# A change to a kernel

A Trainium2 kernel in raw Bass. Each change is traced through the code before it is run; then its result is given, and at the end why.

## The inputs

From the reference program:

~~~python
D_MODEL = 1024
BATCH = 1
SEQ = 512
DEPTH = 2
CHUNK = 64
N_MIXERS = 2
N_RWKV = (DEPTH + 1) // 2
N_MLSTM = DEPTH // 2
EPS = 1e-6
NEG = -1e30
RW_HEAD = 64
RW_HEADS = D_MODEL // RW_HEAD
LORA_W = 64
LORA_A = 64
LORA_G = 160
RW_SEGS = (D_MODEL, LORA_W, D_MODEL, D_MODEL, LORA_A, LORA_G)
RW_IN = sum(RW_SEGS)
GN_EPS = 64e-5
ML_HEADS = 8
ML_QK = D_MODEL // 2 // ML_HEADS
ML_V = D_MODEL // ML_HEADS
ML_QKW = 2 * ML_HEADS * ML_QK
ML_VW = ML_HEADS * ML_V
ML_IN = ML_QKW + 2 * ML_VW + 2 * ML_HEADS
CONV_W = 4
GATE_CAP = 15.0
D_FF = -(-(8 * D_MODEL) // (3 * 256)) * 256
N_RET_LAYERS = (DEPTH + 1) // 2
N_MLA_LAYERS = DEPTH // 2
ROPE_BASE = 10000.0
NORM_EPS = 1e-6
RET_HEADS = 4
RET_QK_DIM = D_MODEL // RET_HEADS
RET_V_DIM = 2 * RET_QK_DIM
RET_WIDTH = RET_HEADS * RET_V_DIM
RET_CHUNK = 128
MLA_HEADS = 16
MLA_NOPE = 128
MLA_ROPE = 64
MLA_V = 128
Q_LORA = 3 * D_MODEL // 4
KV_LORA = D_MODEL // 4
MLA_WIDTH = MLA_HEADS * MLA_V
Q_BLOCK = 128
PLE_DIM = 256
def setup_inputs(seed=0):
    out = dict(first_inputs(seed))
    for name, value in second_inputs(seed + 1).items():
        if name != "x":
            out[name + "_2"] = value
    return out
def setup_inputs(seed=0):
    import zlib
    import numpy as np
    out = dict(_drawn_inputs(seed))
    spreads = {}
    factors = {'rw_w2': 8.0,
     'rw_a0': 7.294,
     'rw_k_k': 6.302,
     'rw_k_a': 4.843,
     'rw_gn_w': 5.672,
     'rw_gn_b': 7.45,
     'ml_conv_b': 8.0,
     'ml_b_i': 23.401,
     'ml_hn_w': 4.421,
     'post_norm_g_2': 2.753,
     'ret_gn_g_2': 3.352,
     'mla_q_norm_g_2': 5.86,
     'mla_kv_norm_g_2': 3.603}
    for name, (base, spread) in spreads.items():
        noise = np.random.default_rng([zlib.crc32(name.encode()), seed]).standard_normal(out[name].shape)
        drawn = base * np.exp(spread * noise) if base else spread * noise
        out[name] = __import__('jax').numpy.asarray(drawn.astype(out[name].dtype))
    for name, factor in factors.items():
        out[name] = (out[name] * factor).astype(out[name].dtype)
    return out
~~~

## The kernel

This version passes the check below. Parts that the changes do not touch are left out, as marked.

~~~python
from contextlib import ExitStack
import numpy as np
import concourse.bass as bass
from concourse import mybir
F32 = mybir.dt.float32
F32R = mybir.dt.float32r
I32 = mybir.dt.int32
ALU = mybir.AluOpType
ACT = mybir.ActivationFunctionType
AX_X = mybir.AxisListType.X
P = 128
T = 512
D = 1024
KD = D // P
# ... lines 15 to 18 left out
SLOT = 2048
SLOTS = 4
# ... lines 21 to 23 left out
ML_HEADS, ML_QK, ML_V, CONV_W, GATE_CAP = 8, 64, 128, 4, 15.0
RET_HEADS, RET_QK, RET_V = 4, 256, 512
# ... lines 26 to 40 left out
    def __init__(self, sem):
        self.sem, self.n = sem, 0
# ... lines 43 to 60 left out
class Chip:
# ... lines 62 to 64 left out
        self.top = (nc.sbuf_base + 31) // 32 * 32
# ... lines 66 to 72 left out
        ring_offset = self.top
        self.ring_offset = ring_offset
# ... lines 75 to 85 left out
        self.gn_eps = self.keep("gn_eps", [P, 1])
        self.bank = [ctx.enter_context(nc.psum_tensor(f"bank{n}", [P, 512], F32)) for n in range(8)]
# ... lines 88 to 90 left out
        self.phase_done = self.sem("phase_done")
# ... lines 92 to 94 left out
        self.entries, self.phase = {}, -1
# ... lines 96 to 101 left out
    def sem(self, name):
        return self.ctx.enter_context(self.nc.semaphore(name))
    def tally(self, name):
        if name not in self.tallies:
            self.tallies[name] = Tally(self.sem(name))
        return self.tallies[name]
    def begin_phase(self):
        self.top = self.floor
# ... lines 110 to 117 left out
    def keep(self, name, shape, dt=F32):
        size = 1
        for n in shape[1:]:
            size *= n
        self.names += 1
        t = self.nc.alloc_sbuf_tensor_at(f"{name}_{self.names}", shape, dt, offset=self.top)
        self.top += (size * 4 + 31) // 32 * 32
        assert self.top <= self.limit, (name, self.top)
        return t
    def over(self, name, shape, dt, offset):
        self.names += 1
        return self.nc.alloc_sbuf_tensor_at(f"{name}_{self.names}", shape, dt, offset=offset)
# ... lines 130 to 144 left out
    def keep_warm(self, pe, n, bank=7):
# ... lines 146 to 151 left out
    def wait_pair(self, pe, u, i=0):
        pe.wait_ge(self.pair_free[u % 2], 2 * (u // 2) + 4 * i)
    def pair(self, u):
        return self.bank[2 * (u % 2)], self.bank[2 * (u % 2) + 1]
    def wait_tile(self, eng, b, j, i=0):
        eng.wait_ge(self.gemm_done, 2 * b + j + 1 + 8 * i)
    def pe_features(self, pe, b0, u0, n, kt, rhs, before=None, split=None):
# ... lines 159 to 200 left out
    def pe_tokens(self, pe, b0, u0, n, kt, lhs, before=None, split=None, between=None):
# ... lines 202 to 236 left out
    def pe_long(self, pe, b0, u0, tiles, halves, kt, rhs, before=None, split=None):
        per = 2 * halves
        step = 8 // per if per == 4 else 2
        def group(i, r):
            for tile in range(2):
                for half in range(halves):
# ... lines 243 to 251 left out
                    for k in range(kt):
# ... lines 253 to 255 left out
                        ends = kk == 0, kk == halves * kt - 1
# ... lines 257 to 272 left out
class Split:
    def __init__(self, chip, b0, n, offset=None):
        self.c, self.b0, self.prefetched, self.swapped = chip, b0, False, False
        self.high_buf = chip.w_high if offset is None else chip.over("w_high", [P, 2, SLOT], F32R, offset)
        self.rounded, self.rest = (Step(chip, name, n, chip.tally(f"{name}{chip.phase % 2}"))
                                   for name in ("w_rounded", "w_rest"))
# ... lines 279 to 293 left out
    def wait(self, pe, b, i=0):
        pe.wait_ge(self.rest.sem, self.rest.of(self.place(b)) + 4 * i)
# ... lines 296 to 298 left out
class Norm:
    def __init__(self, chip, src, dst, tiles, gain, shift=None, bank=4, rstd=None, squares=None,
# ... lines 301 to 305 left out
        self.gain, self.shift, self.bank = gain, shift, chip.bank[bank]
# ... lines 307 to 325 left out
    def root_and_round(self, act, each=None):
        if not self.rooted:
            act.wait_ge(self.mean_square[0], self.mean_square[1] + 1)
            act.activation(self.rstd[:, :], self.bank[:, :], ACT.Sqrt, bias=self.c.eps[:, :],
                           scale=1.0 / (self.tiles * P)).then_inc(self.root[0], 1)
# ... lines 331 to 353 left out
        sem = self.scaled[0] if self.shift or self.high else self.normed[0]
# ... lines 355 to 372 left out
    def wait(self, eng, k):
        eng.wait_ge(self.normed[0], self.normed[1] + k + 1)
    def wait_high(self, eng, k):
        eng.wait_ge(self.rounded[0], self.rounded[1] + k + 1)
class Step:
    def __init__(self, chip, name, results, tally=None):
        tally = tally or chip.step_tally()
        self.name, self.sem, self.base = name, tally.sem, tally.take(results)
    def of(self, k):
        return self.base + k + 1
class Load:
    def __init__(self, chip):
        tally = chip.load_tally()
        self.sem = tally.sem
        self.landed = tally.take(16) + 16
class Entry:
    def __init__(self, chip, split, b0, norm):
        self.split, self.b0, self.norm = split, b0, norm
        split.prefetched = True
        chip.entries[chip.phase] = self
class Tail:
    def __init__(self, chip, offset, u):
        self.c, self.u, self.phase = chip, u, chip.phase
        self.sq = chip.over("tail_squares", [P, 2, T], F32, offset)
        self.acc = chip.over("tail_sum", [P, T], F32, offset + 8 * T)
        self.cols = chip.over("tail_cols", [P, T // P], F32, offset + 12 * T)
        self.root_table = chip.over("root_table", [P, 1], F32, offset + 12 * T + 32)
        self.rstd = chip.bank[5]
        self.squared, self.added = Step(chip, "tail_squared", KD), Step(chip, "tail_added", KD - 2)
        self.mean, self.root, self.inverse, self.spread = (Step(chip, "tail_" + n, 1)
                                                           for n in ("mean", "root", "inverse", "spread"))
        chip.tail = self
# ... lines 405 to 467 left out
class RawEntry:
    def __init__(self, chip, split, b0, gain, high, low):
        self.split, self.b0, self.gain, self.high, self.low = split, b0, gain, high, low
        self.rounded, self.rest = (Step(chip, name, KD, chip.tally(f"{name}{chip.phase % 2}"))
                                   for name in ("entry_rounded", "entry_rest"))
        split.prefetched = True
        chip.entries[chip.phase] = self
    def parts(self, k):
        return self.high(k), self.low(k)
    def wait(self, pe, k):
        pe.wait_ge(self.rest.sem, self.rest.of(k))
    def wait_high(self, pe, k):
        pe.wait_ge(self.rounded.sem, self.rounded.of(k))
class RawTail:
    def __init__(self, chip, offset, ready, scales):
        self.c, self.ready, self.scales, self.phase = chip, ready, scales, chip.phase
        n = len(scales)
        self.acc = chip.over("tail_sums", [P, n, T], F32, offset)
        self.sq = chip.over("tail_squares", [P, n, 2, T], F32, offset + 4 * n * T)
        self.squared, self.added = Step(chip, "tail_squared", n * KD), Step(chip, "tail_added", n * (KD - 2))
        self.mean = Step(chip, "tail_mean", n)
        chip.tail = self
    def next(self):
        return self.c.entries[self.phase + 1]
    def tile_scalar(self, act, n):
        nxt, S = self.next(), len(self.scales)
        self.ready(act, n)
        act.activation(nxt.high(n), self.c.x[:, n, :], ACT.Copy, scale=nxt.gain(n)).then_inc(nxt.rounded.sem, 1)
        for i, scale in enumerate(self.scales):
            if n >= 3:
                act.wait_ge(self.added.sem, self.added.of(S * (n - 3) + i))
            act.activation(self.sq[:, i, n % 2, :] if n else self.acc[:, i, :], self.c.x[:, n, :], ACT.Square,
                           scale=scale(n)).then_inc(self.squared.sem, 1)
    def tile_vector(self, dve, n):
        nxt, S = self.next(), len(self.scales)
# ... lines 503 to 514 left out
        S = len(self.scales)
# ... lines 516 to 544 left out
KAPPA = float(np.exp(-0.5))
CHUNK = 64
NC_ = T // CHUNK
SEGS = ("r", "k", "v", "w", "a", "g")
MIX_ROW = {"r": 0, "w": 1, "k": 2, "v": 3, "a": 4, "g": 5}
class Rwkv:
    def __init__(self, chip):
        size = 4 * KD * T
        self.r_offset, self.k_offset, self.v_offset = chip.top, chip.top + size, chip.top + 2 * size
        self.cum_offset = chip.top + 3 * size
        self.nkk_offset, self.kb_offset = chip.top + 4 * size, chip.top + 5 * size
        self.all = chip.keep("rw_all", [P, 6, KD, T])
# ... lines 557 to 563 stand in the diff
    a = n // 4
    return pe.matmul(out[head_group(n), cols], chip.k("head_groups")[:, 32 * a:32 * a + 32], products,
                     start=(a == 0), stop=(a == 1))
def spread_heads(chip, pe, out, n, rows):
    g, col = head_group(n), 32 * (n % 4) + 2 * (n // 4)
    for h in range(2):
# ... lines 570 to 575 stand in the diff
    h_offset = chip.top
    hz = chip.keep("h", [P, KD, T + 1])
    xx_offset = chip.top
# ... lines 579 to 581 left out
    om = chip.keep("one_less_mix", [P, 6 * KD])
# ... lines 583 to 588 stand in the diff
    squares = lambda n: tmp[:, n % 6, :]
    product = lambda n: tmp[:, 2 + n % 4, :]
    raw = {"r": f.nkk, "k": f.kb, "w": f.nkk, "a": chip.x, "v": v_mix, "g": f.kb}
# ... lines 592 to 603 left out
    b_wa, b_g, b_l, b_v = (chip.take_blocks(n) for n in (1, 1, 1, 4))
    u_r, u_k, u_wa, u_g, u_l, u_v = (chip.take_groups(n) for n in (4, 4, 1, 1, KD, 4))
# ... lines 606 to 613 left out
    summed, scale, normed = Step(chip, "rw_summed", 8), Step(chip, "rw_scale", 4), Step(chip, "rw_normed", KD)
    part, mixed = Step(chip, "rw_part", 6 * KD), Step(chip, "rw_mixed", 6 * KD)
    x_rounded, x_rest = Step(chip, "rw_mix_rounded", 3 * KD), Step(chip, "rw_mix_rest", 3 * KD)
    first_done, low = Step(chip, "rw_first_done", 4), Step(chip, "rw_low", 2)
    lora = Step(chip, "rw_lora", KD)
# ... lines 619 to 625 stand in the diff
        if n < 4:
# ... lines 627 to 629 left out
    def tensor(pe):
# ... lines 631 to 668 left out
        def first(k, n):
# ... lines 670 to 744 left out
    def scalar(act):
# ... lines 746 to 843 left out
        for n in range(KD):
# ... lines 845 to 848 left out
            if n >= 2:
                act.wait_ge(cum.sem, cum.of(n - 2))
            act.activation(sigma(n), chip.pair(u)[0][:, :], ACT.Sigmoid,
# ... lines 852 to 866 stand in the diff
        dve.tensor_scalar(om[:, :], chip.v("mix"), -1.0, 1.0, ALU.mult, ALU.add).then_inc(one_less.sem, 1)
        dve.wait_ge(one_less.sem, one_less.of(1))
        def scale_pair(i):
# ... lines 870 to 875 left out
            dve.scalar_tensor_tensor(out=chip.mod[:, cols], in0=chip.mod[:, cols], scalar=1.0,
                                     in1=chip.v("ada_b")[:, cols], op0=ALU.add, op1=ALU.add).then_inc(scale.sem, 1)
# ... lines 878 to 926 left out
        dve.wait_ge(kk_root.sem, kk_root.of(0))
# ... lines 928 to 934 stand in the diff
        for half in range(2):
# ... lines 936 to 942 stand in the diff
                                     in1=f.k[:, n, :], op0=ALU.mult, op1=ALU.mult).then_inc(bonus.sem, 1)
        for n in range(KD):
# ... lines 945 to 950 stand in the diff
                bonus_tile(3)
                dve.wait_ge(bsum.sem, bsum.of(0))
            evicted(dve, u_l + n, 1)
            dve.tensor_scalar(product(n), f.kb[:, n, :], 1.0, chip.v("k_a")[:, n:n + 1], ALU.subtract, ALU.mult)\
               .then_inc(chain.sem, 1)
            dve.wait_ge(chain.sem, chain.of(3 * n))
            dve.scalar_tensor_tensor(out=f.kb[:, n, :], in0=f.nkk[:, n, :], scalar=-1.0, in1=f.kb[:, n, :],
                                     op0=ALU.mult, op1=ALU.mult).then_inc(chain.sem, 1)
            dve.scalar_tensor_tensor(out=f.k[:, n, :], in0=product(n), scalar=1.0, in1=f.k[:, n, :],
                                     op0=ALU.add, op1=ALU.mult).then_inc(chain.sem, 1)
# ... lines 961 to 966 stand in the diff
# ... lines 967 to 973 left out
    def sync(sp, phase):
# ... lines 975 to 979 left out
        for n in range(2):
            sp.dma_start(w_first[:, n, :], chip.io["first"][n]).then_inc(w_in[n].sem, 16)
        for i in range(4):
            chip.load(sp, b_sh + i)
            sp.dma_start(scales[i // 2][:, i % 2, :], chip.io["first"][2 + i]).then_inc(scale_in[i].sem, 16)
# ... lines 985 to 996 stand in the diff
def rwkv_chunks(chip):
    f = chip.rwkv
    nc = chip.nc
    NS = 2 * (NC_ // 2)
    half_pairs = KD // 2
    low_top = chip.top
    chip.top = chip.x_offset
    SC = [chip.keep("scores_0", [P, 2, NC_, 3 * CHUNK])]
    BK = [chip.keep("keys", [P, NC_, 2 * CHUNK])]
    assert chip.top <= chip.x_offset + KD * T * 4
    chip.top = low_top
    SC.append(chip.keep("scores_1", [P, 2, NC_, 3 * CHUNK]))
    UV = [chip.keep(f"u_v_{n}", [P, NC_, 2, CHUNK]) for n in range(2)]
    slots = [chip.ring_offset + 4 * SLOT * n for n in range(SLOTS)]
# ... lines 1011 to 1024 stand in the diff
    prod_, half = chip.keep("block_product", [64, 512]), chip.keep("block_half", [64, 8, 8])
# ... lines 1026 to 1037 stand in the diff
    level = per("level", 4)
    solved, flipped = per("solved", 18), per("flipped", 1)
# ... lines 1040 to 1046 stand in the diff
    wu_mm, u_out, w_out = per("wu_mm", 2), per("u_out", 4), per("w_out", 2)
    no_mm, n_out, o_out = per("no_mm", 2), per("n_out", 1), per("o_out", 1)
    gr_mm, g_out, r_add = per("gr_mm", 2), per("g_out", 2), per("r_add", 2)
    US = 2 * (NC_ - 1)
    gs_mm, os_mm = per("state_mm", 1, US - 2), per("state_out_mm", 1, US)
# ... lines 1052 to 1057 left out
    gate_mm, spread_mm, bonus = per("gate_mm", 1), per("bonus_spread", 1), per("bonus", 1)
# ... lines 1059 to 1074 left out
    def systems(buf, p):
        return buf[:, p, :].rearrange("p (s n) -> p s n", n=CHUNK)
    def chunk(c):
        return slice(c * CHUNK, (c + 1) * CHUNK)
# ... lines 1079 to 1085 stand in the diff
        return 7 if p == 1 else 5
    def outer_at(p):
        return {KD - 2: 4, KD - 1: 0}.get(p, 6)
# ... lines 1089 to 1096 left out
    def scores_of(p, par):
        return SC[p % 3][rows(par), :, par:NC_:2, :].rearrange("p h c n -> p (h c) n")
# ... lines 1099 to 1104 stand in the diff
                c = 4 * part + n
                for h in range(2):
                    mm = pe.matmul(chip.bank[first_bank(p) + 2 * part + h][:, n * P:(n + 1) * P]
                                   .rearrange("p (a t) -> p a t", a=2), keys_of(p)[rows(h), c, :], f.all[rows(h), 0:5:4, p, chunk(c)], start=True, stop=True)
                    if n == 3:
                        mm.then_inc(s_mm.sem, 1)
# ... lines 1111 to 1118 left out
        def keys(p):
# ... lines 1120 to 1206 left out
        def all_scores(n):
            keyed.wait(pe, n)
            scores(n, 0)
            scores(n, 1)
# ... lines 1211 to 1224 left out
        def second_x(q):
            x1_out.wait(pe, q)
            level.wait(pe, q, 3)
            both(0, lambda k, par, h, c: pe.matmul(
                to(k, par, h, c), systems(f.kb, q)[rows(par), system(h, c), :], X1[rows(par), system(h, c), :],
                start=True, stop=True), t2_mm)
        def second_y(q):
            t2_out.wait(pe, q)
            y1_out.wait(pe, q)
# ... lines 1234 to 1241 stand in the diff
        bk_out.wait(pe, 0)
        new_rows(1)
        r_out.wait(pe, 1)
        all_scores(2)
# ... lines 1246 to 1306 left out
        for c in range(1, NC_):
# ... lines 1308 to 1338 left out
            if c == NC_ - 2:
                gated.wait(pe, 6)
                f.sq_done.wait(pe, 3)
                for n in range(6):
# ... lines 1343 to 1358 stand in the diff
            act.activation(f.cum[:, n, :], chip.bank[gate_at(n) + 1][:, :], ACT.Copy, scale=chip.v("gn_w")[:, n:n + 1])\
               .then_inc(gate_out.sem, 1)
        def gate_bias(n):
            bonus.wait(act, n)
# ... lines 1363 to 1371 left out
        def results_out(o):
            no_mm.wait(act, o, 0)
            act.activation(systems(f.k, o), bank(new_at(o), CHUNK), ACT.Copy).then_inc(n_out.sem, 1)
            no_mm.wait(act, o, 1)
            act.activation(systems(f.nkk, o), bank(new_at(o) + 1, CHUNK), ACT.Copy).then_inc(o_out.sem, 1)
# ... lines 1377 to 1389 left out
        def rows_and_values_out(n):
# ... lines 1391 to 1400 left out
            act.activation(V[64:P, 2:NC_:2, :, :], v_[64:P, 0:3, :, :], ACT.Copy).then_inc(v_out.sem, 1)
            act.activation(V[64:P, 0, :, :], v_[64:P, 3, :, :], ACT.Copy).then_inc(v_out.sem, 1)
        def new_rows_out(n):
            r_mm.wait(act, n)
            act.activation(systems(f.k, n), bank(rows_bank(n), CHUNK), ACT.Copy).then_inc(r_out.sem, 1)
# ... lines 1406 to 1413 left out
        def flip(p):
            solved.wait(act, p)
            if p >= 2:
                inv_out[0][0].wait(act, p - 2)
# ... lines 1418 to 1434 stand in the diff
        flip(1)
        t2_out_of(0)
        new_rows_out(2)
        for p in range(2, KD):
# ... lines 1439 to 1448 left out
            if p == 2:
# ... lines 1450 to 1456 stand in the diff
# ... lines 1457 to 1483 left out
        for c in range(1, NC_):
# ... lines 1485 to 1499 left out
            if c < NC_ - 1:
                gate_copy(c + 1)
                gate_bias(c + 1)
# ... lines 1503 to 1527 stand in the diff
        product8 = prod_[:, 0:128].rearrange("p (b i j) -> p b i j", b=2, i=8)
        product = prod_[:, :].rearrange("p (i j k) -> p i j k", i=8, j=8)
        def solve_blocks(p):
            y_blocks = blocks(sub[:, p % 2, 1, :])
# ... lines 1532 to 1536 left out
            elif p == 0:
                dve.wait_ge(diagonal.sem, diagonal.of(0))
# ... lines 1539 to 1572 left out
            rows_done[0] += count
        def merge(q, mm, out, dst, old, at_):
            mm.wait(dve, q)
            dve.tensor_tensor(dst, bank(at_, CHUNK), old, ALU.add).then_inc(out.sem, 1)
        def mask(n, only=None):
            if n >= 3:
                gr_mm.wait(dve, n - 3)
                no_mm.wait(dve, n - 3)
            if n == 2:
                bk_mm.wait(dve, 1)
            for part in range(2) if only is None else (only,):
                for h in range(2):
                    s_mm.wait(dve, n, 2 * part + h)
                    dve.tensor_tensor(SC[n % 3][:, h, 4 * part:4 * part + 4, CHUNK:3 * CHUNK],
                                      bank(first_bank(n) + 2 * part + h, P),
                                      chip.k("causal").unsqueeze(1).to_broadcast([P, 4, P]), ALU.mult)\
                       .then_inc(masked.sem, 1)
        def bonus_tile(n):
            spread_mm.wait(dve, n)
            av_mm.wait(dve, n)
            dve.tensor_tensor(f.v[:, n, :], chip.bank[gate_at(n)][:, :], f.v[:, n, :], ALU.mult).then_inc(bonus.sem, 1)
# ... lines 1594 to 1606 left out
        def merge_y(q):
            if q:
                wu_mm.wait(dve, q - 1)
            merge(q, y1_mm, y1_out, Y1[:, :, :], XY[q % 2][:, 1, :, :], 1)
        def merges(q):
            merge_x(q)
            merge_y(q)
# ... lines 1614 to 1634 stand in the diff
        merges(1)
        take_rows(2)
        for p in range(3, KD):
            n, q, o = p + 1, p - 1, p - 2
# ... lines 1639 to 1645 stand in the diff
            if A:
                mask(n)
# ... lines 1648 to 1709 left out
        collect_late(NC_ - 2)
        ada_sum.wait(dve, 2 * KD - 1)
# ... lines 1712 to 1717 stand in the diff
                masked.wait(pool, 2, 0)
# ... lines 1719 to 1732 left out
        for g in range(2):
            pool.tensor_copy(f.r[:, half_pairs * g:half_pairs * (g + 1), chunk(0)],
                             f.nkk[:, half_pairs * g:half_pairs * (g + 1), chunk(0)]).then_inc(summed.sem, 1)
        y2_mm.wait(pool, KD - 1)
        for c in range(1, NC_ - 1):
            for g in range(2):
                u = 2 * c + g
                here = slice(half_pairs * g, half_pairs * (g + 1))
# ... lines 1741 to 1745 left out
    def collect(pool, u):
# ... lines 1747 to 1749 left out
        pool.tensor_tensor(r, r, f.nkk[:, half_pairs * g:half_pairs * (g + 1), chunk(c)], ALU.add)\
# ... lines 1751 to 1761 stand in the diff
                if t >= 2:
# ... lines 1763 to 1765 left out
        def send_lower(p):
            masked.wait(sp, p)
# ... lines 1768 to 1779 left out
        def send_inverse(p, which=(0, 1)):
            for n in which:
                (flipped, solved)[n].wait(sp, p)
# ... lines 1783 to 1789 stand in the diff
                                 sub[32 * par:32 * par + 32, p % 2, n, 0:256].rearrange("s (i j) -> s i j", j=16))\
                      .then_inc(inv_out[n][par].sem, 16)
        def fetch_inverse(p, n):
            if p >= 2:
                (x1_out, y1_out)[n].wait(sp, p - 2)
            for par in range(2):
                inv_out[n][par].wait(sp, p)
                sp.dma_start(XY[p % 2][rows(par), n, :, :],
                             xy_dram[par, n, :, 0:CHUNK, :].rearrange("s r t -> r s t")).then_inc(inv_in[n].sem, 16)
# ... lines 1799 to 1840 left out
    diagonal = Step(chip, "ch_diagonal", 1)
    return tensor, scalar, vector, gpsimd, sync
def rwkv_output(chip):
    chip.limit = SBUF - 8 * SLOT
# ... lines 1845 to 1960 left out
    chip.floor = chip.base_floor
# ... lines 1962 to 1973 left out
class Seven:
    A11, S1, S2, A12, S3, S4, A22 = range(7)
    QUARTER = KD // 2
    def __init__(self, chip, blocks, behind, lower, s1, s2, s4, extra, moving, banks):
        self.c, self.blocks, self.behind, self.lower = chip, blocks, behind, lower
        self.s1, self.s2, self.s4, self.extra, self.moving, self.banks = s1, s2, s4, extra, moving, banks
        n = len(blocks)
        self.done, self.seeded = Step(chip, "seven_done", 5 * n), Step(chip, "seven_seeded", 3 * n)
        self.summed, self.joined = Step(chip, "seven_summed", 4 * n), Step(chip, "seven_joined", 2 * n)
        self.rounded, self.rest = Step(chip, "seven_rounded", 7 * n), Step(chip, "seven_rest", 7 * n)
# ... lines 1984 to 2078 left out
        w_high, w_low, bank = self.high_place(d, i), self.place(d, i, 1), self.bank(d, name)
# ... lines 2080 to 2111 left out
class Forms:
    def __init__(self, chip, raw, shift, high, low, freed):
        self.c, self.raw, self.shift, self.freed = chip, raw, shift, freed
        offset = chip.top
        self.own_low = chip.keep("forms_low", [P, 3, KD // 2, HALF], F32R)
        self.own_raw = chip.over("forms", [P, 3, KD // 2, HALF], F32, offset)
        self.own_high = chip.keep("forms_high", [P, 3, KD // 2, HALF], F32R)
        self.h_high, self.h_low = high, low
        self.made, self.rounded, self.rest = (Step(chip, "forms_" + n, 4) for n in ("made", "rounded", "rest"))
# ... lines 2121 to 2185 left out
    for part in FF_UNITS:
# ... lines 2187 to 2197 left out
    first = Split(chip, b0, 2)
# ... lines 2199 to 2223 left out
    here = [chip.tally(f"ada_here{s}") for s in range(2)]
# ... lines 2225 to 2251 left out
        for p, part in enumerate(FF_UNITS):
# ... lines 2253 to 2304 left out
        for p, part in enumerate(FF_UNITS):
# ... lines 2306 to 2429 left out
        for p, part in enumerate(FF_UNITS):
# ... lines 2431 to 2559 left out
    li, bsum, ee, mm_, mt = (rows[0:H, n, :] for n in range(5))
# ... lines 2561 to 2566 left out
    here = [chip.tally(f"ada_here{s}") for s in range(2)]
# ... lines 2568 to 2575 left out
    b_v, u_v = chip.take_blocks(4), chip.take_groups(4)
# ... lines 2577 to 2586 left out
    s_mm, wt = Step(chip, "ml_s_mm", 3 * H), Step(chip, "ml_weight", 3 * H)
# ... lines 2588 to 2760 left out
        act.activation(lf, lf, ACT.Exp, scale=-GATE_CAP).then_inc(gate.sem, 1)
# ... lines 2762 to 2931 left out
        def mask(hd):
            pool.wait_ge(bc_ready.sem, bc_ready.of(hd))
            if hd >= 2:
                pool.wait_ge(ex.sem, ex.of(7 * (hd - 2) + 3))
            pool.affine_select(out=dg[:, hd % 2, :].rearrange("p (a t) -> p a t", a=ST),
                               in_=m_all[:, hd, :].rearrange("p (a t) -> p a t", a=ST), compare_op=ALU.is_ge,
                               fill=1e30, base=0, pattern=[[0, ST], [1, P]], channel_multiplier=-1)\
                .then_inc(dgm.sem, 1)
# ... lines 2940 to 3002 left out
    def __init__(self, chip, column, tables_first=False):
        self.chip, self.column = chip, column
        if not tables_first:
            self.ang, self.turns = chip.keep("angle", [P, T]), chip.keep("turns", [P, T])
        self.pos = chip.over("positions", [P, T], I32, chip.top)
        self.cos, self.sin = chip.keep("cos", [P, T]), chip.keep("sin", [P, T])
        if tables_first:
            self.ang, self.turns = chip.keep("angle", [P, T]), chip.keep("turns", [P, T])
        self.pos_ready = Load(chip)
        self.reduced = Step(chip, "rope_reduced", 8)
        self.sines = Step(chip, "rope_sines", 3)
        self.ready = Step(chip, "rope_ready", 1)
# ... lines 3015 to 3037 left out
        for q, part in enumerate((TWO_PI_1, TWO_PI_2, TWO_PI_3)):
# ... lines 3039 to 3046 left out
    def wait(self, eng):
        eng.wait_ge(self.ready.sem, self.ready.of(0))
class Post:
    def __init__(self, chip, y, split, b0, u0):
        self.y, self.split, self.b0, self.u0 = y, split, b0, u0
        chip.post, self.chip, self.phase = self, chip, chip.phase
    def next(self):
        return self.chip.entries[self.phase + 1]
def retention(chip):
    ST, RH = T // P, RET_HEADS
# ... lines 3057 to 3081 left out
    before = chip.tail
# ... lines 3083 to 3088 left out
    both, roots, inverse = Step(chip, "ret_both", 1), Step(chip, "ret_in_root", 2), Step(chip, "ret_inverse", 2)
# ... lines 3090 to 3097 left out
    s_mm, wt = Step(chip, "ret_scores", RH * ST), Step(chip, "ret_weight", RH * ST)
# ... lines 3099 to 3124 left out
        def scores(hd):
            pe.wait_ge(qk_rest.sem, qk_rest.of(4 * hd + 3))
            if hd:
                pe.wait_ge(scaled.sem, scaled.of(hd * VT - 1))
            for i in range(ST):
                out = chip.bank[4 + i][:, i * P:T]
                for a in range(2):
                    pe.matmul(out, k_high[:, a, tok(i)], q_high[:, a, i * P:T], start=(a == 0), stop=False)
                    pe.matmul(out, k_high[:, a, tok(i)], q_low[:, a, i * P:T], start=False, stop=False)
                    mm = pe.matmul(out, k_low[:, a, tok(i)], q_high[:, a, i * P:T], start=False, stop=(a == 1))
                mm.then_inc(s_mm.sem, 1)
# ... lines 3136 to 3431 left out
        chip.entries[chip.phase] = self
        split.prefetched = split.swapped = True
    def tensor(self, pe):
        chip = self.c
# ... lines 3436 to 3455 left out
        chip, a = self.c, self.a
# ... lines 3457 to 3522 left out
    def wait(self, pe, k):
        pe.wait_ge(self.rest.sem, self.rest.of(k))
# ... lines 3525 to 3531 left out
    chip.top = chip.base_floor + 4 * 6 * KD * T
# ... lines 3533 to 3542 left out
        tail, chip.out_ready = None, added
# ... lines 3544 to 3608 left out
    chip.top = chip.base_floor + 7 * 4 * KD * T
# ... lines 3610 to 3619 left out
    before = chip.tail
# ... lines 3621 to 3643 left out
    s_mm = Step(chip, "mla_scores", H * ST)
    masked, top = (Step(chip, "mla_" + n, H * ST) for n in ("masked", "max"))
# ... lines 3646 to 3657 left out
    def row(j, first=0, last=None):
# ... lines 3659 to 3665 left out
        chip.pe_features(pe, b_r, u_r, 1, KD, h_parts, split=split)
        chip.pe_features(pe, b_g, u_g, 4, KD, h_parts, split=split)
# ... lines 3668 to 3698 left out
            def scores(hd):
                a = hd % 4
                for j in range(ST):
                    if hd:
                        pe.wait_ge(ex.sem, ex.of((hd - 1) * ST + j))
                    out, keys = chip.bank[4 + j][:, 0:(j + 1) * P], slice(0, (j + 1) * P)
                    pe.matmul(out, qn_high[:, a, tok(j)], kn_high[:, a, keys], start=True, stop=False)
                    pe.matmul(out, qn_high[:, a, tok(j)], kn_low[:, a, keys], start=False, stop=False)
                    pe.matmul(out, qn_low[:, a, tok(j)], kn_high[:, a, keys], start=False, stop=False)
                    pe.matmul(out, qr[:, a, tok(j)], kr_high[:, keys], start=False, stop=False)
                    pe.matmul(out, qr[:, a, tok(j)], kr_low[:, keys], start=False, stop=True).then_inc(s_mm.sem, 1)
# ... lines 3710 to 3997 left out
        chip = Chip(nc, ctx, io)
        const_ready = chip.sem("const_ready")
        phase_done, out_done = chip.phase_done, chip.sem("out_done")
        programs, syncs = [], []
        for phase in phases:
# ... lines 4003 to 4097 left out
    both = weight_blocks(w[:, :2 * P], KD, P), weight_blocks(w[:, FF:FF + 2 * P], KD, P)
# ... lines 4099 to 4102 left out
    for part, n in zip(FF_UNITS, FF_PARTS):
# ... lines 4104 to 4197 left out
def kernel(**inputs):
# ... lines 4199 to 4215 left out
    io = {name: nc.dram_tensor(f"in_{name}", a.shape, mybir.dt.from_np(a.dtype), kind="ExternalInput").ap()
          for name, a in arrays.items()}
    io["y"] = nc.dram_tensor("out_y", (D, T), F32, kind="ExternalOutput").ap()
# ... lines 4219 to 4221 left out
~~~

## The check

Each version is built for the chip and then run in the instruction-level simulator with its race detector on. The run must end, and the outputs must be finite and agree with the reference within bounds. A version can fail by a data race, a semaphore race, a deadlock, NaN or inf, wrong values, a read of memory that it has not written, or a refusal by the build. The simulator fills memory that was never written with NaN and refuses most reads of bytes that still belong to an earlier tile.

## Change 1, to the kernel above

~~~diff
--- before.py
+++ after.py
@@ -557,7 +557,11 @@
         self.r, self.k, self.v, self.cum, self.nkk, self.kb = (self.all[:, n, :, :] for n in range(6))
         self.bsum = chip.keep("rw_bsum", [P, T])
         self.sgl = chip.keep("rw_sgl", [P, 2, T])
+        self.ends = chip.keep("chunk_decay", [P, KD, NC_])
         chip.floor = chip.top
+        self.grown, self.kept = PerPair(chip, "grown", 2, named=True), PerPair(chip, "kept", 1, named=True)
+        self.keyed, self.s_mm = PerPair(chip, "keyed", 4, named=True), PerPair(chip, "s_mm", 4, named=True)
+        self.zeros_out = PerPair(chip, "zeros_out", 64, 1, named=True)
 def head_group(n):
     return slice(32 * (n % 4), 32 * (n % 4) + 32)
 def sum_heads(chip, pe, out, n, products, cols=slice(0, T)):
@@ -570,6 +574,27 @@
         mm = pe.matmul(out[h * HEAD:(h + 1) * HEAD, :], chip.ident[g, col + h:col + h + 1].to_broadcast([32, HEAD]),
                        rows[g, :], start=True, stop=True)
     return mm
+def pair_chunks(buf, p):
+    return buf[:, p, :].rearrange("p (s n) -> p s n", n=CHUNK)
+def grow(f, act, p):
+    cum = pair_chunks(f.cum, p)
+    if p:
+        f.keyed.wait(act, p - 1)
+        f.kept.wait(act, p - 1)
+    act.activation(f.e[:, :, 1:CHUNK + 1], cum, ACT.Exp, scale=-KAPPA).then_inc(f.grown.sem, 1)
+    act.activation(f.en[:, :, :], cum, ACT.Exp, scale=KAPPA).then_inc(f.grown.sem, 1)
+    f.grown.wait(act, p, 0)
+    act.activation(f.ends[:, p, :], f.e[:, :, CHUNK], ACT.Copy).then_inc(f.kept.sem, 1)
+def key(f, dve, p, keys, keys_free):
+    f.grown.wait(dve, p)
+    a, r = pair_chunks(f.nkk, p), pair_chunks(f.r, p)
+    dve.tensor_tensor(a, a, f.e[:, :, 0:CHUNK], ALU.mult).then_inc(f.keyed.sem, 1)
+    dve.tensor_tensor(r, r, f.e[:, :, 1:CHUNK + 1], ALU.mult).then_inc(f.keyed.sem, 1)
+    keys_free()
+    two = keys[:, :, :].rearrange("p (c a) n -> p c (a n)", a=2).rearrange("p c (a n) -> p c a n", n=CHUNK)
+    for here, old in ((two[:, :, 0:4:3, :], f.kb), (two[:, :, 1:3, :], f.k)):
+        dve.tensor_tensor(here, pair_chunks(old, p).rearrange("p (c a) n -> p c a n", a=2),
+                          f.en[:, :, :].rearrange("p (c a) n -> p c a n", a=2), ALU.mult).then_inc(f.keyed.sem, 1)
 def rwkv_project(chip):
     chip.limit = SBUF
     f = chip.rwkv = Rwkv(chip)
@@ -583,6 +608,13 @@
     c_col = chip.keep("c_col", [P, KD])
     exp_table = chip.keep("exp_table", [P, 1])
     rstd_cols = chip.keep("rstd_cols", [P, T // P])
+    f.e_offset = xx_offset + 4 * KD * T
+    f.e = chip.over("decay", [P, NC_, CHUNK + 1], F32, f.e_offset)
+    f.en = chip.over("growth", [P, NC_, CHUNK], F32, f.e_offset + 4 * NC_ * (CHUNK + 1))
+    zero = chip.over("zero", [P, 260], F32, f.e_offset + 4 * NC_ * (2 * CHUNK + 1))
+    slots_2 = chip.ring_offset + 4 * SLOT * 2
+    f.first_keys = [chip.over("keys", [P, NC_, 2 * CHUNK], F32, slots_2 + n * 24 * NC_ * CHUNK) for n in range(2)]
+    f.xy_dram = chip.nc.dram_tensor("scratch_inverse", (2, 2, 8, CHUNK + 1, CHUNK), F32, kind="Internal").ap()
     h, shifted = lambda k: hz[:, k, 1:T + 1], lambda k: hz[:, k, 0:T]
     rn, sigma = tmp[:, 0, :], lambda n: tmp[:, n % 2, :]
     rstd, total = chip.bank[4][:, :], v_mix[:, 0, :]
@@ -619,7 +651,8 @@
     kk_sq, kk_sum, kk_root = Step(chip, "rw_kk_sq", KD), Step(chip, "rw_kk_sum", 2), Step(chip, "rw_kk_root", 1)
     kk_inverse, kk_spread, kk = Step(chip, "rw_kk_inverse", 2), Step(chip, "rw_kk_spread", KD), Step(chip, "rw_kk", KD)
     chain, bonus = Step(chip, "rw_key_chain", 3 * KD), Step(chip, "rw_bonus", KD)
-    cum, bsum, bcopy = Step(chip, "rw_cumsum", KD), Step(chip, "rw_bsum", 2), Step(chip, "rw_bsum_copied", 1)
+    cum, bsum = Step(chip, "rw_cumsum", KD), Step(chip, "rw_bsum", 2)
+    first, zeroed = Step(chip, "rw_first", 1), Step(chip, "rw_zeroed", 1)
     def evicted(eng, u, n):
         eng.wait_ge(chip.pair_free[u % 2], 2 * (u // 2) + n + 1)
     def r_done(eng, n):
@@ -852,15 +885,16 @@
                            bias=chip.v("w0")[:, n:n + 1]).then_inc(chip.pair_free[u % 2], 1)
             act.activation(f.kb[:, n, :], chip.pair(u)[1][:, :], ACT.Sigmoid,
                            bias=chip.v("a0")[:, n:n + 1]).then_inc(chip.pair_free[u % 2], 1)
+        act.wait_ge(cum.sem, cum.of(KD - 1))
+        grow(f, act, 0)
         for n in range(KD):
             chip.wait_tile(act, b_v + n // 2, n % 2)
             u = u_v + n // 2
             act.activation(f.v[:, n, :], chip.pair(u)[n % 2][:, :], ACT.Copy).then_inc(chip.pair_free[u % 2], 1)
             if n == 1 or n == 3:
                 split_v.high(act, b_v + 2 + n // 2)
-        act.activation(exp_table[:, :], chip.gn_eps[:, :], ACT.Exp)
-        act.wait_ge(bsum.sem, bsum.of(1))
-        act.activation(f.bsum[:, :], chip.bank[4][:, :], ACT.Copy).then_inc(bcopy.sem, 1)
+            if n == 6:
+                grow(f, act, 1)
     def vector(dve):
         dve.memset(hz[:, :, 0:1], 0.0).then_inc(one_less.sem, 1)
         dve.wait_ge(vec_in.sem, vec_in.landed)
@@ -928,7 +962,7 @@
         dve.tensor_scalar(rn, rn, 1e-12, -1.0, ALU.max, ALU.mult).then_inc(kk_inverse.sem, 1)
         dve.wait_ge(kk_inverse.sem, kk_inverse.of(0))
         dve.reciprocal(rn, rn).then_inc(kk_inverse.sem, 1)
-        def key(n):
+        def unit_key(n):
             dve.wait_ge(kk_spread.sem, kk_spread.of(n))
             dve.scalar_tensor_tensor(out=f.nkk[:, n, :], in0=f.k[:, n, :], scalar=chip.v("k_k")[:, n:n + 1],
                                      in1=chip.bank[4 + n % 4][:, :], op0=ALU.mult, op1=ALU.mult).then_inc(kk.sem, 1)
@@ -936,7 +970,7 @@
             for n in range(4 * half, 4 * half + 4):
                 rest("v", n)
             for n in range(4 * half, 4 * half + 4):
-                key(n)
+                unit_key(n)
         def bonus_tile(n):
             dve.wait_ge(chain.sem, chain.of(3 * n + 2))
             dve.scalar_tensor_tensor(out=product(n), in0=f.r[:, n, :], scalar=chip.v("r_k")[:, n:n + 1],
@@ -945,6 +979,9 @@
             evicted(dve, u_l + n, 0)
             dve.tensor_tensor_scan(f.cum[:, n, :], chip.k("chunk_keep"), sigma(n), 0.0, ALU.mult, ALU.add)\
                .then_inc(cum.sem, 1)
+        dve.wait_ge(cum.sem, cum.of(KD - 1))
+        dve.memset(f.e[:, :, 0:1], 1.0).then_inc(first.sem, 1)
+        dve.memset(zero[:, :], 0.0).then_inc(zeroed.sem, 1)
         dve.wait_ge(kk.sem, kk.of(KD - 1))
         for n in range(KD):
             if n == 4:
@@ -961,6 +998,11 @@
             if n % 4:
                 bonus_tile(n - 1)
         bonus_tile(KD - 1)
+        dve.wait_ge(first.sem, first.of(0))
+        dve.wait_ge(chain.sem, chain.of(3 * KD - 1))
+        dve.wait_ge(bonus.sem, bonus.of(KD - 1))
+        for n in range(2):
+            key(f, dve, n, f.first_keys[n], lambda: chip.wait_tile(dve, b_v + 1 + n, 1))
     def gpsimd(pool):
         for n in range(2):
             pool.wait_ge(first_rounded.sem, first_rounded.of(n))
@@ -985,12 +1027,18 @@
         sp.dma_start(chip.const[:, :], chip.io["const"]).then_inc(const_in.sem, 16)
         for b in range(b_r, chip_end):
             chip.load(sp, b)
+        sp.wait_ge(zeroed.sem, zeroed.of(0))
+        wide = f.xy_dram.rearrange("a x s r t -> (a x s r t)").rearrange("(p n) -> p n", p=P)
+        for n in range(4):
+            sp.dma_start(wide[:, n * 260:(n + 1) * 260], zero[:, :]).then_inc(f.zeros_out.sem, 16)
+    f.bsum_done = bsum
+    f.u_end = u_v + 4
     chip_end = chip.blocks
     return tensor, scalar, vector, gpsimd, sync
 class PerPair:
-    def __init__(self, chip, name, per, pairs=KD):
+    def __init__(self, chip, name, per, pairs=KD, named=False):
         self.per = per
-        self.step = Step(chip, "ch_" + name, per * pairs)
+        self.step = Step(chip, "ch_" + name, per * pairs, chip.tally("ch_" + name) if named else None)
         self.sem = self.step.sem
     def wait(self, eng, p, k=None):
         eng.wait_ge(self.sem, self.step.of(p * self.per + (self.per - 1 if k is None else k)))
@@ -1011,14 +1059,14 @@
     ada_slots = [chip.over("ada_slot", [P, 2, D], F32, slots[n]) for n in (1, 3)]
     W = chip.keep("w_rows", [P, NS, CHUNK])
     X1, Y1, Tm = (chip.keep(n, [P, NS, CHUNK]) for n in ("inv", "inv_t", "step_t"))
-    ends = chip.keep("chunk_decay", [P, KD, NC_])
+    ends = f.ends
     assert chip.top <= SBUF - 8 * SLOT
     SC.append(chip.over("scores_2", [P, 2, NC_, 3 * CHUNK], F32, slots[2]))
-    BK.append(chip.over("keys_1", [P, NC_, 2 * CHUNK], F32, slots[2]))
     UV.append(chip.over("u_v_2", [P, NC_, 2, CHUNK], F32, slots[2] + 24 * NC_ * CHUNK))
-    e, en = chip.keep("decay", [P, NC_, CHUNK + 1]), chip.keep("growth", [P, NC_, CHUNK])
     XY = [chip.keep("inverse_16", [P, 2, NS, CHUNK]),
           chip.over("inverse_16", [P, 2, NS, CHUNK], F32, slots[0])]
+    assert chip.top <= f.e_offset
+    chip.top = f.e_offset + 4 * NC_ * (2 * CHUNK + 1)
     Lm0 = chip.keep("level", [P, NS, CHUNK])
     Lm = [Lm0, chip.over("level", [P, NS, CHUNK], F32, slots[0] + 8 * NC_ * CHUNK)]
     low_t, sub = chip.keep("block_rows", [64, 272]), chip.keep("block_inverse", [64, 2, 2, 272])
@@ -1026,12 +1074,13 @@
     f.table = chip.over("gn_table", [P, 1], F32, low_top)
     f.sq = chip.over("sq", [P, KD, T], F32, chip.x_offset)
     lt_dram = nc.dram_tensor("scratch_rows", (2, 8, CHUNK + 1, CHUNK), F32, kind="Internal").ap()
-    xy_dram = nc.dram_tensor("scratch_inverse", (2, 2, 8, CHUNK + 1, CHUNK), F32, kind="Internal").ap()
+    xy_dram, zeros_out = f.xy_dram, f.zeros_out
     def per(name, n, pairs=KD):
         return PerPair(chip, name, n, pairs)
-    cleared, first = Step(chip, "ch_cleared", 2), Step(chip, "ch_first", 1)
-    grown, kept, keyed = per("grown", 2), per("kept", 1), per("keyed", 4)
-    s_mm, masked = per("s_mm", 4), per("masked", 4)
+    chip.entries[chip.phase] = f
+    cleared, bsum_copied = Step(chip, "ch_cleared", 1), Step(chip, "ch_bsum_copied", 1)
+    grown, kept, keyed, s_mm = f.grown, f.kept, f.keyed, f.s_mm
+    masked = per("masked", 4)
     bk_mm, bk_out = per("bk_mm", 2), per("bk_out", 2)
     av_mm, a_out, v_out = per("av_mm", 2), per("a_out", 1), per("v_out", 3)
     r_mm, r_out = per("r_mm", 1), per("r_out", 1)
@@ -1040,7 +1089,6 @@
     rows_out, rows_in = per("rows_out", 32), per("rows_in", 16)
     inv_out = [[per(f"inv_out_{n}_{par}", 16) for par in range(2)] for n in range(2)]
     inv_in = [per(f"inv_in_{n}", 32) for n in range(2)]
-    zeros_out = Step(chip, "ch_zeros_out", 32)
     t1_mm, t1_out, t2_mm, t2_out = per("t1_mm", 1), per("t1_out", 1), per("t2_mm", 1), per("t2_out", 1)
     x1_mm, x1_out, y1_mm, y1_out = per("x1_mm", 1), per("x1_out", 1), per("y1_mm", 1), per("y1_out", 1)
     y2_mm, y2_out = per("y2_mm", 1), per("y2_out", 1)
@@ -1079,7 +1127,7 @@
     def system(h, c):
         return 4 * h + c // 2
     def keys_of(p):
-        return BK[1 if p == 1 else 0]
+        return f.first_keys[p] if p < 2 else BK[0]
     def first_bank(p):
         return 0 if p == 1 else 4
     def rows_bank(p):
@@ -1099,6 +1147,7 @@
     ROWS_EARLY = 8
     ROWS_AT = (0, 0, 0, 1, 1, 1, 1, 2)
     LOADS_AT = (0, 0, 0, 1, 1, 0, 0, 0)
+    phase = chip.phase
     def tensor(pe):
         def scores(p, part):
             for n in range(4):
@@ -1234,8 +1283,14 @@
             both(1, lambda k, par, h, c: pe.matmul(
                 to(k, par, h, c), Tm[rows(par), system(h, c), :], Y1[rows(par), system(h, c), :],
                 start=True, stop=True), y2_mm)
-        all_scores(0)
+        keyed.wait(pe, 0)
+        scores(0, 1)
+        pe.wait_ge(bsum_copied.sem, bsum_copied.of(0))
+        scores(0, 0)
+        chip.wait_pair(pe, f.u_end)
+        chip.wait_pair(pe, f.u_end + 1)
         all_scores(1)
+        pe.wait_ge(chip.phase_done, 4 * phase)
         turned(0)
         turned(1)
         new_rows(0)
@@ -1343,16 +1398,7 @@
                     sum_heads(chip, pe, chip.bank[6], n, f.sq[:, n, 0:T // 2], slice(0, T // 2))
         pe.sem_inc(chip.gemm_done, 2)
     def scalar(act):
-        act.wait_ge(first.sem, first.of(0))
-        def grow(p):
-            cum = systems(f.cum, p)
-            if p:
-                keyed.wait(act, p - 1)
-                kept.wait(act, p - 1)
-            act.activation(e[:, :, 1:CHUNK + 1], cum, ACT.Exp, scale=-KAPPA).then_inc(grown.sem, 1)
-            act.activation(en[:, :, :], cum, ACT.Exp, scale=KAPPA).then_inc(grown.sem, 1)
-            grown.wait(act, p, 0)
-            act.activation(ends[:, p, :], e[:, :, CHUNK], ACT.Copy).then_inc(kept.sem, 1)
+        act.activation(f.bsum[:, :], chip.bank[4][:, :], ACT.Copy).then_inc(bsum_copied.sem, 1)
         def gate_copy(n):
             gate_mm.wait(act, n)
             wu_mm.wait(act, n)
@@ -1418,17 +1464,15 @@
                 inv_out[0][1].wait(act, p - 2)
             act.activation(square(sub[:, p % 2, 0, :]), square(sub[:, p % 2, 1, :]).rearrange("p m j -> p j m"), ACT.Copy)\
                .then_inc(flipped.sem, 1)
-        grow(0)
-        grow(1)
         keys_out(0)
         rows_and_values_out(0)
-        grow(2)
+        grow(f, act, 2)
         keys_out(1)
         rows_and_values_out(1)
         new_rows_out(0)
         new_rows_out(1)
         flip(0)
-        grow(3)
+        grow(f, act, 3)
         keys_out(2)
         rows_and_values_out(2)
         t1_out_of(0)
@@ -1450,7 +1494,7 @@
                 t1_out_of(q)
             if A:
                 if n + 1 < KD:
-                    grow(n + 1)
+                    grow(f, act, n + 1)
                 if p > 2:
                     flip(p)
                 keys_out(n)
@@ -1503,25 +1547,12 @@
             if c == 2:
                 o_high(1)
     def vector(dve):
-        dve.memset(e[:, :, 0:1], 1.0).then_inc(first.sem, 1)
-        dve.memset(XY[0][:, :, :, :], 0.0).then_inc(cleared.sem, 1)
-        dve.memset(sub[:, :, :, :], 0.0).then_inc(cleared.sem, 1)
-        dve.wait_ge(cleared.sem, cleared.of(1))
-        dve.memset(sub[:, :, 1, 0:256:17], 1.0).then_inc(diagonal.sem, 1)
-        dve.wait_ge(first.sem, first.of(0))
-        def key(p):
-            grown.wait(dve, p)
-            a, r = systems(f.nkk, p), systems(f.r, p)
-            dve.tensor_tensor(a, a, e[:, :, 0:CHUNK], ALU.mult).then_inc(keyed.sem, 1)
-            dve.tensor_tensor(r, r, e[:, :, 1:CHUNK + 1], ALU.mult).then_inc(keyed.sem, 1)
-            if p >= 2:
-                bk_mm.wait(dve, p - 1 if p > 2 else 0)
-            two = keys_of(p)[:, :, :].rearrange("p (c a) n -> p c (a n)", a=2).rearrange("p c (a n) -> p c a n", n=CHUNK)
-            pairs_of = lambda ap: ap.rearrange("p (c a) n -> p c a n", a=2)
-            dve.tensor_tensor(two[:, :, 0:4:3, :], pairs_of(systems(f.kb, p)), pairs_of(en[:, :, :]), ALU.mult)\
-               .then_inc(keyed.sem, 1)
-            dve.tensor_tensor(two[:, :, 1:3, :], pairs_of(systems(f.k, p)), pairs_of(en[:, :, :]), ALU.mult)\
-               .then_inc(keyed.sem, 1)
+        def next_key(p):
+            key(f, dve, p, keys_of(p), lambda: bk_mm.wait(dve, p - 1) if p > 2 else None)
+        def clear():
+            dve.memset(sub[:, :, :, :], 0.0).then_inc(cleared.sem, 1)
+            dve.wait_ge(cleared.sem, cleared.of(0))
+            dve.memset(sub[:, :, 1, 0:256:17], 1.0).then_inc(diagonal.sem, 1)
         def blocks(ap):
             return ap.rearrange("p (b x) -> p b x", b=2)[:, :, 0:128].rearrange("p b (i j) -> p b i j", j=16)[:, :, 0:8, 0:8]
         low_blocks, low_all = blocks(low_t), square(low_t)
@@ -1614,21 +1645,20 @@
         def last_merge(o):
             y1_out.wait(dve, o)
             merge(o, y2_mm, y2_out, Y1[:, :, :], Y1[:, :, :], 1)
-        key(0)
-        key(1)
         mask(0)
+        clear()
         mask(1)
         take_rows(2)
         solve_blocks(0)
         solve_corner(0)
-        key(2)
+        next_key(2)
         mask(2)
         solve_blocks(1)
         solve_corner(1)
         merges(0)
         last_merge(0)
         solve_blocks(2)
-        key(3)
+        next_key(3)
         add_reads(0)
         mask(3)
         solve_corner(2)
@@ -1639,7 +1669,7 @@
             A = n < KD
             last_merge(o)
             if A:
-                key(n)
+                next_key(n)
             solve_blocks(p)
             start_corner(p)
             finish_corner(p)
@@ -1712,6 +1742,7 @@
         ada_finish(chip, dve, 3 * KD, 5 * KD, ada_biased, ada_one_plus)
         collect_late(NC_ - 1)
     def gpsimd(pool):
+        zeros_out.wait(pool, 0)
         for p in range(KD):
             masked.wait(pool, p)
             if p == 1:
@@ -1751,11 +1782,6 @@
             .then_inc(summed.sem, 1)
     def sync(sp, phase):
         sp.wait_ge(chip.phase_done, 4 * phase)
-        sp.wait_ge(cleared.sem, cleared.of(0))
-        wide = xy_dram.rearrange("a x s r t -> (a x s r t)").rearrange("(p n) -> p n", p=P)
-        zero = XY[0][:, :, :, :].rearrange("p x s n -> p (x s n)")
-        for n in range(2):
-            sp.dma_start(wide[:, n * 520:(n + 1) * 520], zero[:, 0:520]).then_inc(zeros_out.sem, 16)
         loads_sent = [0]
         def send_rows(count):
             for t in range(loads_sent[0], loads_sent[0] + count):
@@ -1783,7 +1809,7 @@
                 if p:
                     inv_in[n].wait(sp, p - 1)
                 elif n == 0:
-                    sp.wait_ge(zeros_out.sem, zeros_out.of(31))
+                    zeros_out.wait(sp, 0)
                 for par in range(2):
                     sp.dma_start(xy_dram[par, n].rearrange("s r t -> (s r t)").rearrange("(b x) -> b x", x=1040)[:, 0:1024]
                                  .rearrange("b (i t) -> b i t", t=CHUNK)[:, :, 0:16],
~~~

### Trace

1. The hunks, in order.
 - `Rwkv`: adds `ends` [P,8,8] below the floor, and the `PerPair` steps `grown`, `kept`, `keyed`, `s_mm`, `zeros_out`.
 - Module functions `pair_chunks`, `grow`, `key` replace the local versions of the chunk phase.
 - Project buffers: `f.e`, `f.en`, `zero` at `f.e_offset`; `first_keys` in the ring; `xy_dram`.
 - Project steps: `bcopy` goes, `first` and `zeroed` come.
 - Project scalar: `grow` for pairs 0 and 1; the copy of bank 4 to `f.bsum` leaves.
 - Project vector: rename to `unit_key`, two memsets, `key` for pairs 0 and 1.
 - Project sync: four DMAs of zeros. `PerPair` gets `named`.
 - Chunk buffers: `ends`, `e`, `en`, `keys_1` are no longer made here; `chip.top` is moved past `f.en`.
 - Chunk steps: `entries[phase] = f`, `bsum_copied`, shared steps.
 - Chunk tensor: early scores, two `wait_pair`, then a `phase_done` wait.
 - Chunk scalar, vector, gpsimd, sync: matching calls and waits.

2. Zeros DMA. `xy_dram` holds 2·2·8·65·64 = 133120 elements, 1040 per partition. Four pieces of 260 cover it. Four increments of 16 give 64, and `PerPair(chip, "zeros_out", 64, 1)` waits for base + 64. The full count is waited for, and the sum agrees.

3. Chunk space, in bytes above the floor. `scores_1` 12288, two `u_v` 8192, `W` 2048, `X1`, `Y1`, `Tm` 6144, `XY[0]` 4096: 32768. `hz` takes 4·8·513 = 16416, so `e_offset` is 16416 + 16384 = 32800. The assertion `chip.top <= f.e_offset` holds by 32 bytes. `f.e` is 2080 bytes and `f.en` 2048, so `Lm0` starts at `e_offset` + 4128, on top of `zero`. Pool starts with `zeros_out.wait(pool, 0)`; the writer of `Lm0` is left out.

4. Early PE work. `scores(0, 1)` writes banks 6 and 7 after `keyed`; DVE read the spread banks in `unit_key` before that. `scores(0, 0)` writes banks 4 and 5 after `bsum_copied`. The scalar copy has lost its `bsum.of(1)` wait, and `f.bsum_done` is read on no printed line. Is bank 4 finished? Scalar presumably enters behind the phase barrier, whose driver lines are left out. Nothing printed shows a failure here.

5. Banks 0 to 3 for pair 1. `wait_pair(f.u_end)` and `wait_pair(f.u_end + 1)` cover both parities up to the last v eviction. The PE then waits for `4 * phase`, after its own project program has ended. No cycle appears.

6. Cycle between scalar and vector in the project? `grow(f, act, 1)` stands after v tile 6 and waits for `keyed` of pair 0. `key` 0 waits for tile 1 of block `b_v + 1`, which is v tile 3. Scalar has evicted tiles 0 to 6 by then, and the a-gate sigmoids that the chain needs precede the v loop. `key` 1 waits for tile 1 of `b_v + 2`, tile 5, and for `grown` 1. All can proceed.

7. Reuse of `e` and `en`. `grow` 1 waits for all four `keyed` of pair 0 and for `kept`. `grow` 2, in the next phase, does the same for pair 1. `first.of(0)` orders the column of ones before the first read. Among the `e`/`en` users themselves the order is complete.

8. Keys. `first_keys[0]` fills the first 4096 bytes of slot 2, and `first_keys[1]` is 12288 bytes further, the upper half of slot 3. The waits name blocks `b_v + 1` and `b_v + 2`, which suits `b_v % 4 == 1`. The list that gives `b_v` its number is partly left out, so this cannot be confirmed. In the chunk phase `SC[2]` also covers slot 2; `mask(2)` has `bk_mm.wait(dve, 1)`. `u_v_2` lies exactly on `first_keys[1]`; its writer is the values eviction of pair 2, whose waits are left out. Pair 2 uses `BK[0]`, now untouched by pair 0, so the dropped `bk_mm` wait is no loss.

9. What do `f.e`, `f.en` and `zero` cover in the project? `e_offset` is `xx_offset` plus one [P, KD, T] buffer. The allocations between `xx_offset` and `one_less_mix` are left out. Two added waits speak for an overlap: `grow` 0 needs only `cum` tile 0, yet scalar waits for `cum.of(KD - 1)`, and DVE waits for it before the memsets. That is the wait for the last reader of `sigma`, which is `tmp[:, n % 2, :]`. So `e_offset` appears to be where `tmp` begins.

10. On that placement, `tmp` rows are 2048 bytes: row 0 at 0 to 2047, row 1 at 2048 to 4095, row 2 at 4096 to 6143. `f.e` covers 0 to 2079, `f.en` 2080 to 4127, `zero` 4128 to 5167. The last 32 bytes of `f.en` and the whole of `zero` lie in row 2. `product = lambda n: tmp[:, 2 + n % 4, :]` uses row 2 for n = 0 and n = 4.

11. Order of those accesses. DVE issues `memset(zero)`, then `tensor_scalar(product(0), ...)`. SP's zero DMAs wait only for `zeroed`, and DVE does not wait for `zeros_out` before writing `product(0)`. Scalar's `act.activation(f.en[:, :, :], cum, ACT.Exp, ...)` waits for `cum` only, while DVE writes and reads `product(0)` and PE reads the bonus product of tile 0. The two sides share no semaphore until `grown`. DVE's `chain` and `bonus` waits stand before `key` and do not hold scalar back. The DMA could also carry products in place of zeros into `xy_dram`.

12. Operand legality. The new DVE products read SBUF only. The `[:, :, 0:4:3, :]` and `[:, :, 1:3, :]` views pair with two-chunk views of equal shape. Nothing is refused.

13. Weighing. The counts, the space and the printed semaphores hold. The riskiest places are the row 2 overlap of step 10, inferred from the `cum` waits because the allocation of `tmp` is left out, and the slot match of step 8. Both would appear as unordered accesses, and the DMA read of `zero` against the write of `product(0)` would come first. Forecast: a data race, with room for a pass if `tmp` starts elsewhere.

Verdict before the run: it fails with a data race (chance of passing: 42 in 100).

### Result

The version failed with a data race.

~~~text
PsumBankConflict: PSUM bank conflict (core 0): DVE READ(bank4) and the earlier Activation READ(bank4) both use PSUM bank 4, partitions 0-31, and nothing orders them: the earlier instruction is Activation instruction #164 and engine DVE is only synchronized with Activation instructions through #163.
Prior Instruction I-16435 : ACT Activation wait:S[phase_done]>=4 out=[dt.float32@rw_bsum_16_64_set:[[512, 128], [1, 512]]] in=[dt.float32@bank4_set:[[512, 128], [1, 512]], 0, 1, 0] func=ActivationFunctionType.Copy  update:S[step2]++1
Current Instruction I-19978 : DVE TensorTensor wait:S[ch_s_mm]>=1 out=[dt.float32@scores_0_44_92_set+64:[[3072, 128], [192, 4], [1, 128]]] in=[dt.float32@bank4_set:[[512, 128], [1, 512]], dt.float32@const_9_57_set+704:[[1090, 128], [0, 4], [1, 128]]] op=AluOpType.mult  update:S[step3]++1
~~~

## Trying a fix

The earlier instruction is Activation's copy of bank 4 to `f.bsum`; the current one is DVE's first `tensor_tensor` of `mask(0)`, released by `ch_s_mm` >= 1. The change issues `scores(0, 1)` before `scores(0, 0)`, but `mask` still counts as if part 0 came first. Part 1, in banks 6 and 7, supplies counts 1 and 2; part 0, in banks 4 and 5 behind `bsum_copied`, supplies 3 and 4. So count 1 releases a read of bank 4 before its scores exist and with no order after the copy. The wait for bank 5 has the same slip. A repair must put every pair 0 read behind its own scores. Waiting for count 4 does so and keeps the order of `masked`; swapping the parts could upset its left-out readers. The other pairs use `all_scores`, part 0 first.

~~~diff
--- before.py
+++ after.py
@@ -1614,5 +1614,5 @@
             for part in range(2) if only is None else (only,):
                 for h in range(2):
-                    s_mm.wait(dve, n, 2 * part + h)
+                    s_mm.wait(dve, n, 2 * part + h if n else 3)
                     dve.tensor_tensor(SC[n % 3][:, h, 4 * part:4 * part + 4, CHUNK:3 * CHUNK],
                                       bank(first_bank(n) + 2 * part + h, P),
~~~

For pair 0, index 3 means all four score increments, and the last two follow PE's wait for the Activation copy, so DVE's reads of banks 4 and 5 come after both. PE needs nothing from `mask(0)` before `scores(0, 0)`, so no cycle is added. No total or buffer changes. The run had reached the chunk phase, which speaks against the feared `zero` overlap; left-out waits on the relocated keys remain the main risk. Chance of passing: 85 in 100.

The patched version passed the check.

By the code, value 4 puts all of `mask(0)` behind pair 0's scores, and the pass agrees. It cures the fault with slightly more order than needed: bank 4 needs only value 3. Nothing is added for banks 6 and 7, because `mask` reads part 0 first and bank 5 already needs value 4. The change stays whole. "The other pairs use `all_scores`" is printed only for pairs 1 and 2; the rest is a guess. The patched version was not run on a chip.

## Why change 1 failed

The rule comes from the code: where one engine's compute instructions alone raise a semaphore, as PE's matmuls do here, a wait for a count covers only the increments that come first in the producer's issue order, so its value must be high enough to include the result that is read. The passing kernel's `all_scores(0)` issued part 0 first, the order in which `mask(0)` counted.

A chip would be harmed when the accesses meet: the Trainium skill's PSUM page says that a ScalarE read and a VectorE read of one bank and quadrant collide, and that colliding reads mostly return wrong data. DVE could also mask bank 4 before its scores exist.

The trace in hindsight. The outcome was forecast rightly but by a wrong cause: step 13 ranked the `zero` and `product(0)` overlap first.

Step 4, "Nothing printed shows a failure here": it traced the swapped order but not the waits of `mask(0)`. Step 13, "the printed semaphores hold": `s_mm` does not.

Steps 9 to 11 rested on a guess at where `tmp` begins. The patched version keeps those lines and ran clean under the race detector, so the forecast race did not show there. It likewise reported nothing on step 8's slot doubt, which rested on left-out lines. The message shows the scalar copy behind `phase_done`, as step 4 presumed.

To carry over. When a producer's issue order is swapped under one counting semaphore, recompute for each consumer wait which results its value now covers, and check that they include what is read behind that wait.
